# A change to a kernel

A Trainium2 kernel in raw Bass. Each change is traced through the code before it is run; then its result is given, and at the end why.

## The inputs

From the reference program:

~~~python
D_MODEL = 1024
BATCH = 1
SEQ = 512
DEPTH = 2
MEM_LEN = 256
EPS = 1e-6
POS_OFFSET_MAX = 1024
N_GROUPS_MIX = 4
GROUP_W = 256
D_MIX = N_GROUPS_MIX * GROUP_W
MLA_HEADS = 4
MLA_Q_RANK = 256
MLA_KV_RANK = 128
MLA_NOPE = 64
MLA_ROPE = 32
MLA_QK_DIM = MLA_NOPE + MLA_ROPE
MLA_V = GROUP_W // MLA_HEADS
ROPE_THETA = 10000.0
Q_BLOCK = 128
POOL_WINDOWS = (2, 4, 8, 16)
POOL_GROUP = GROUP_W // len(POOL_WINDOWS)
SWA_HEADS = 4
SWA_KV_HEADS = 2
SWA_HEAD_DIM = GROUP_W // SWA_HEADS
SWA_WINDOW = 128
CONV_W = 3
CONV_CH = GROUP_W
A_COLS = MLA_Q_RANK + MLA_KV_RANK + MLA_ROPE
B_COLS = GROUP_W
C_COLS = (SWA_HEADS + 2 * SWA_KV_HEADS) * SWA_HEAD_DIM
D_COLS = 3 * CONV_CH
IN_COLS = A_COLS + B_COLS + C_COLS + D_COLS
XA_HEADS = 4
XA_HEAD_DIM = 64
N_EXPERT_GROUPS = 4
EXPERTS_PER_GROUP = 8
N_EXPERTS = N_EXPERT_GROUPS * EXPERTS_PER_GROUP
TOP_K = 2
D_EXPERT = 256
MOE_BLOCK = 256
kernel_name = "hybrid_parallel_heads_mla_pool_swa_conv_hmoe"
~~~

The reference program's inputs, by name, type and shape:

~~~text
x: float32 [1, 512, 1024]
mem: float32 [1, 256, 1024]
positions: int32 [1, 512]
norm_mix: float32 [2, 1024]
w_in: float32 [2, 1024, 1952]
mla_g_cq: float32 [2, 256]
mla_w_uq: float32 [2, 256, 384]
mla_g_ckv: float32 [2, 128]
mla_w_ukv: float32 [2, 128, 512]
mla_g_q: float32 [2, 96]
mla_g_k: float32 [2, 96]
pool_w: float32 [2, 4, 64, 64]
pool_scale: float32 [2, 256]
swa_g_q: float32 [2, 64]
swa_g_k: float32 [2, 64]
swa_sinks: float32 [2, 4]
conv_w: float32 [2, 3, 256]
conv_b: float32 [2, 256]
mix_out_norm: float32 [2, 1024]
w_mix_out: float32 [2, 1024, 1024]
norm_xa: float32 [2, 1024]
norm_mem: float32 [2, 1024]
xa_w_q: float32 [2, 1024, 256]
xa_w_kv: float32 [2, 1024, 512]
xa_g_q: float32 [2, 64]
xa_g_k: float32 [2, 64]
xa_w_o: float32 [2, 256, 1024]
norm_ffn: float32 [2, 1024]
w_group: float32 [2, 1024, 4]
b_group: float32 [2, 4]
w_expert: float32 [2, 1024, 32]
b_expert: float32 [2, 32]
w_gate: float32 [2, 32, 1024, 256]
w_up: float32 [2, 32, 1024, 256]
w_down: float32 [2, 32, 256, 1024]
~~~

## The kernel

This version passes the check below. Parts that the changes do not touch are left out, as marked.

~~~python
from contextlib import ExitStack
from itertools import cycle
import concourse.bass as bass
from concourse import mybir
import math
import numpy as np
ALU = mybir.AluOpType
ACT = mybir.ActivationFunctionType
F32 = mybir.dt.float32
F32R = mybir.dt.float32r
BF16 = mybir.dt.bfloat16
I32 = mybir.dt.int32
U32 = mybir.dt.uint32
AX_X = mybir.AxisListType.X
P = 128
SEQ = 512
D = 1024
DEPTH = 2
KD = D // P
NT = SEQ // P
# ... lines 21 to 23 left out
GW = 256
HD = 64
QK = 96
ROPE = 32
# ... lines 28 to 35 left out
NG = 4
MIX_ORDER = (0, 1, 3, 2)
NE = 32
EPG = NE // NG
FF = 256
SLOTS = 64
PAIRS = NE // 2
OVF = 16
SORTED = 2 * SEQ + SLOTS
HALVES = 2
NEG = -1e30
BIG = 1e30
HALF = P // 2
# ... lines 49 to 80 left out
        for half in range(2):
# ... lines 82 to 103 left out
    shape = (DEPTH, PAIRS, 2, P, 2, KD // 2, FF)
# ... lines 105 to 113 left out
        self.job = {}
        self.order = []
    def use(self, name, bank, frees=1):
        self.full[bank] += 1
        self.job[name] = (bank, self.full[bank], self.free[bank])
        self.free[bank] += frees
        self.order.append(name)
# ... lines 121 to 128 left out
    kind, _, pair, _ = unit
# ... lines 130 to 146 left out
def dense_plan(units):
# ... lines 148 to 183 left out
    def mix(t, *items):
        for k in items:
            b.use(("mix", t, *MIX_ITEMS[k]), next(ring))
# ... lines 187 to 286 left out
    route(2)
# ... lines 288 to 298 stand in the diff
    for b in (head, step, tail):
        back = b is not head
        b.use(("gu",), 4, frees=2)
        if not back:
            for k in range(2):
# ... lines 304 to 319 stand in the diff
    xa_kv_ready=2 * NM, x_ssq=2, x_rstd=2, xn_ready=NT, hT_ready=2 * NT, hT1_ready=2 * NT, hT2_ready=2 * NT,
# ... lines 321 to 333 stand in the diff
    head, step, tail = moe_plans()
    ctx = ExitStack()
    with ctx:
# ... lines 337 to 339 left out
        E_BYTES = 3 * 8192
        wgu = [at(f"wgu{s}", [P, 2, 2, KD // 2, 2, FF], F32, 2 * s * E_BYTES) for s in range(2)]
        wdn = [at(f"wdn{s}", [P, 2, 2, D], F32, 2 * s * E_BYTES + 32768) for s in range(2)]
# ... lines 343 to 351 left out
        sqC_ = at("sqC_", [P, 2, SEQ], F32, E_BYTES)
        sqP = at("sqP", [P, 2, SEQ], F32, E_BYTES + 10240)
        windowed = [at("windowed0", [P, SEQ], F32, E_BYTES + 14336), at("windowed1", [P, SEQ], F32, E_BYTES + 4096)]
        sqS = at("sqS", [P, 2, SEQ], F32, E_BYTES + 16384)
        sqM = at("sqM", [P, 2, SEQ], F32, E_BYTES + 20480)
# ... lines 357 to 380 left out
        X = at("X", [P, NT, D], F32, o)
# ... lines 382 to 397 left out
        sqA = at("sqA", [P, 3, SEQ], F32, o + 6144)
# ... lines 399 to 405 left out
        rt = at("rt", [P, 16, NT * NE], F32, o + 8192)
# ... lines 407 to 413 left out
        yhi = at("yhi", [P, 2, D], F32R, late)
        diag = at("diag", [P, 2 * NT, P], F32, late + 4096)
        ranked = at("ranked", [P, 2 * NT, P], F32, late + 12288)
        ylo = at("ylo", [P, 2, D], F32R, late + 8192)
# ... lines 418 to 421 left out
        comb = at("comb", [P, 4, 512], F32, late + 4096)
# ... lines 423 to 428 left out
        Wt = at("Wt", [P, 2, SEQ], F32R, late)
# ... lines 430 to 433 left out
        hhT = at("hhT", [P, 2, P], F32, late + 6144)
        late += 7168
        assert late == o - 8192
        def small(name, shape, dt=F32):
            nonlocal o
            n = int(np.prod(shape[1:])) * (2 if dt == BF16 else 4)
            got = at(name, shape, dt, o)
            o += -(-n // 32) * 32
            return got
# ... lines 443 to 447 left out
        ones16 = small("ones16", [P, P], BF16)
        iota = small("iota", [P, SEQ])
        ones = small("ones", [P, 2])
# ... lines 451 to 473 left out
        stat = small("stat", [P, 32])
        rsq_h = small("rsq_h", [P, 32])
        rsq_t = small("rsq_t", [P, 32])
# ... lines 477 to 483 stand in the diff
        rC = small("rC", [P, NT, 8])
        ssqA = small("ssqA", [P, NT, 8])
# ... lines 486 to 492 stand in the diff
        sink_e = small("sink_e", [P, 2, 4])
# ... lines 494 to 499 left out
        slot_0 = small("slot_0", [P, 1])
        slot = small("slot", [P, 1])
        ws = small("ws", [P, PAIRS])
        wsq = small("wsq", [P, 1])
        M16 = small("M16", [P, NT, NE], BF16)
# ... lines 505 to 507 left out
        ps = ctx.enter_context(nc.psum_tensor("ps", [P, 8, 512], F32))
        S = {n: ctx.enter_context(nc.semaphore(n)) for n in (*LAYER_COUNTS, *MOE_COUNTS)}
# ... lines 510 to 516 left out
        sem = lambda n: ctx.enter_context(nc.semaphore(n))
# ... lines 518 to 523 left out
        comb_kept, comb_added = map(sem, ("comb_kept", "comb_added"))
# ... lines 525 to 527 left out
        def done(l, name, n):
            return l * LAYER_COUNTS[name] + n
        def mdone(l, p, name, n):
            return (l * PAIRS + p) * MOE_COUNTS[name] + n
        def mjob(l, p, name):
            first = isinstance(p, int) and p == 0
# ... lines 534 to 560 left out
        def freed(name):
            return bank_free[dense.job[name][0]]
        def mfreed(name):
            return moe_free[(step if name in step.job else head if name in head.job else tail).job[name][0]]
        def wait_apart(eng, semaphore, value):
            eng.wait_ge(semaphore, value)
            eng.sem_inc(waited, 1)
# ... lines 568 to 591 left out
        def _(sp):
# ... lines 593 to 619 left out
            for l in range(DEPTH):
# ... lines 621 to 665 left out
                with sp.If(n_ovf > 0):
                    multiplied(l, PAIRS - 2, ("down", 1))
                    with sp.Fori(0, n_ovf) as q:
# ... lines 669 to 671 left out
                        row, j = l * PAIRS + e // 2, e % 2
                        for half in range(2):
                            sp.dma_start(wgu[0][:, half, 0].rearrange("p c u n -> p (c u n)"),
                                         expert_rows(wgu_d[half], row, j)).then_inc(ovf_w, 16)
                        sp.dma_start(wdn[0][:, 0].rearrange("p c n -> p (c n)"),
                                     expert_rows(wd_d, row, j)).then_inc(ovf_w, 16)
                    wait_apart(sp, ovf_pe, (before + n_ovf) * OVF_PE)
                multiplied(l, PAIRS - 2, ("down", 1))
# ... lines 680 to 690 stand in the diff
        def _(pool):
# ... lines 692 to 715 left out
            combined, scaled = nc.gpsimd.tensor_tensor, nc.gpsimd.tensor_scalar
            def row(i):
                return rt[:, i, 0:NE]
            table, low = rt[:, 2, 0:4 * OVF], rt[:, 2, 4 * OVF:5 * OVF]
            expert, first, second, split = (table[:, k * OVF:(k + 1) * OVF] for k in range(4))
# ... lines 721 to 769 left out
            for l in range(DEPTH):
# ... lines 771 to 790 stand in the diff
        @block.scalar
        def _(act):
            def copy(dst, src, scale=1.0):
                return nc.scalar.activation(dst, src, ACT.Copy, scale=scale)
# ... lines 795 to 815 left out
            def exponentials(l, unit, u, pr):
                kind, t, _, nk = unit
# ... lines 818 to 847 left out
            for l in range(DEPTH):
# ... lines 849 to 1062 left out
                for t in range(NT):
                    copy(xhi[:, t], X[:, t], scale=rstd_x[:, t:t + 1]).then_inc(S["xhi_ready"], 1)
                act.wait_ge(S["exp_arg"], done(l, "exp_arg", 1))
                nc.scalar.activation(rt[:, 10, 0:NT * NG], rt[:, 10, 0:NT * NG], ACT.Exp)
                nc.scalar.activation(rt[:, 11, 0:NT], rt[:, 11, 0:NT], ACT.Exp)
# ... lines 1068 to 1075 stand in the diff
                    return act.value_load(spans[0:1, bass.ds(e, 1)], min_val=0, max_val=2 * SEQ)
                def from_first(j, s0):
                    copy(xw[:, :, j, 0:SLOTS], xgT[:, :, bass.ds(s0, SLOTS)])
# ... lines 1079 to 1085 left out
                def first_windows(chunks, signal):
# ... lines 1087 to 1090 left out
                    act.nop().then_inc(S[signal], 1)
                def windows_second(p):
                    act.drain()
                    for j in range(2):
# ... lines 1095 to 1103 stand in the diff
                        wait_apart(act, S["G_used"], done(l, "G_used", 2))
                        for j in range(2):
                            from_first(j, first_spans[j])
                    for c in range(0, KD, 2):
                        bank = mfull(act, l, 0, ("sorted", half, c))
                        copy(xgT[:, c, half * SEQ:(half + 1) * SEQ], bank, scale=gains[:, 2, c:c + 1]
                             ).then_inc(mfreed(("sorted", half, c)), 1)
# ... lines 1111 to 1115 left out
                def step_(p, parity, ahead):
# ... lines 1117 to 1136 left out
                    for h in range(2):
                        bank, n, _ = mjob(l, p, ("down", h))
# ... lines 1139 to 1177 left out
        def _(dve):
# ... lines 1179 to 1182 left out
            def mean_eps(dst, src, n):
                ts(dst, src, 1.0 / n, EPS, ALU.mult, ALU.add)
# ... lines 1185 to 1231 left out
            def normalised(l, unit, u, pr):
                kind, _, _, nk = unit
# ... lines 1234 to 1249 left out
            def turned(l, unit, u, pt):
                if turned_banks(unit) == 2:
                    bank = full(dve, l, ("T", unit, 1))
                    w = turned_width(unit)
                    nc.vector.tensor_copy(pt[:, u % 2, 512:512 + w], bank[:, 0:w]).then_inc(freed(("T", unit, 1)), 1)
            def output_gained(l, unit):
                kind, t = unit[:2]
                c = {"mla": 4, "swa": 6}[kind]
                bank = emptied(dve, l, ("O", kind, t))
                tt(yT[:, c:c + 2, t * P:(t + 1) * P], bank[:, 0:2 * P].rearrange("p (c m) -> p c m", c=2),
# ... lines 1260 to 1271 stand in the diff
                    g, h = MIX_ITEMS[k]
                    bank = full(dve, l, ("mix", t, g, h))
                    xh = X[:, t, h * 512:(h + 1) * 512]
                    stt(xh, bank, rstdY[:, g, t:t + 1], xh, ALU.mult, ALU.add).then_inc(freed(("mix", t, g, h)), 1)
# ... lines 1276 to 1285 left out
            def is_first(out_, code, n, op):
                shape = [P, NT, n]
# ... lines 1288 to 1299 left out
            for w in range(4):
                rows = slice((w % 2) * HALF, (w % 2 + 1) * HALF)
                nc.vector.memset(inv_w[rows, w // 2:w // 2 + 1], 1.0 / WINDOWS[w])
                nc.vector.memset(inv_n[rows, w // 2, :], float(WINDOWS[w]))
            def positions_turned():
# ... lines 1305 to 1332 left out
                for c in range(2):
                    stt(inv_n[:, c], iota[:, 0:16], 1.0, inv_n[:, c], ALU.add, ALU.min)
# ... lines 1335 to 1340 stand in the diff
                dve.wait_ge(gains_in, (l + 1) * 16)
                for i in range(l, NM):
                    for h in range(2):
                        bank = full(dve, l, ("memT", i, h))
                        g = gains[:, 3, 4 * h:4 * h + 4].unsqueeze(2).to_broadcast([P, 4, P])
                        tt(hmT[:, 4 * h:4 * h + 4, i * P:(i + 1) * P], bank.rearrange("p (c m) -> p c m", c=4), g,
                           ALU.mult).then_inc(freed(("memT", i, h)), 1)
# ... lines 1348 to 1498 left out
                def pool_out(m):
                    bank = emptied(dve, l, ("pool", m))
                    ts(yT[:, m], bank, pool_s[:, 2 + m:3 + m], None, ALU.mult).then_inc(freed(("pool", m)), 1)
                    signal("yP_ready")
                def key_transposed(t):
                    bank = full(dve, l, ("kAT", t))
                    ts(kTA[0:QK, :, t * P:(t + 1) * P], bank[0:QK].rearrange("p (h m) -> p h m", h=4),
                       g_qk[0:QK, 1:2], None, ALU.mult).then_inc(freed(("kAT", t)), 1)
                    signal("kAT_ready")
                def sums_taken(job):
# ... lines 1509 to 1522 stand in the diff
                        pooled(0)
# ... lines 1524 to 1641 left out
                def r32(i):
                    return rt[:, i].rearrange("p (t e) -> p t e", t=NT)
# ... lines 1644 to 1671 left out
                shape = [P, 2, NT, NE]
# ... lines 1673 to 1681 left out
                def row(i):
                    return rt[:, i, 0:NE]
# ... lines 1684 to 1693 left out
                by_half = "p (g t e) -> p g t e"
                ranked_from = bank[:, 0:NT * NE].rearrange(by_half, g=HALVES, e=NE)
                counted = bank[:, NT * NE:]
                n_lists = HALVES * NE
                nc.vector.tensor_tensor_scan(rt[:, 4, 1:n_lists], counted[:, 0:n_lists - 1],
                                             rt[:, 2, NT:NT + n_lists - 1], 0.0, ALU.add, ALU.add)
                dve.drain()
                lists = rt[:, 4, 0:n_lists].rearrange("p (g e) -> p g e", g=HALVES)
# ... lines 1702 to 1708 stand in the diff
                    stt(xlo[:, t], X[:, t], rstd_x[:, t:t + 1], xhi[:, t].bitcast(F32), ALU.mult, ALU.subtract)
                    signal("xlo_ready")
                def one_hot(t):
# ... lines 1712 to 1717 left out
                    stt(hot, iota[:], place[:, 1, t:t + 1], hot.bitcast(F32), ALU.is_equal, ALU.add)
# ... lines 1719 to 1730 stand in the diff
                        ts(xgT[:, c, half * SEQ:(half + 1) * SEQ], bank, gains[:, 2, c:c + 1], None,
                           ALU.mult).then_inc(mfreed(("sorted", half, c)), 1)
# ... lines 1733 to 1770 left out
                def placed():
                    shape = [P, 2 * NT, P]
                    tt(diag[:], ident[:].unsqueeze(1).to_broadcast(shape),
                       flat(srel).unsqueeze(2).to_broadcast(shape), ALU.mult)
                    nc.vector.memset(all_ones, 1.0)
# ... lines 1776 to 1792 stand in the diff
                    dve.drain()
                    stt(Wt[:, parity], places[:, 1], slot[:], W1[:], ALU.is_equal, ALU.add)
                    dve.drain()
                    ts(slot[:], slot[:], float(P), None, ALU.add)
                    signal("Wt_ready")
# ... lines 1798 to 1814 stand in the diff
                        slot_weights()
                        dve.wait_ge(S["places_ready"], done(l, "places_ready", 2))
                        spread(parity)
                    for h in range(2):
                        dve.wait_ge(S["yhi_ready"], mdone(l, p, "yhi_ready", h + 1))
                        bank = ps[:, step.job["down", h][0], :]
                        c = slice(h * 512, (h + 1) * 512)
                        stt(ylo[:, parity, c], bank, ws[:, bass.ds(p, 1)], yhi[:, parity, c].bitcast(F32),
                            ALU.mult, ALU.subtract).then_inc(mfreed(("down", h)), 1)
# ... lines 1824 to 1826 left out
                one_hot(1)
# ... lines 1828 to 1840 stand in the diff
                placed()
                chosen(rank_k, rank)
# ... lines 1843 to 1850 left out
                step_(PAIRS - 1, 1, True)
# ... lines 1852 to 1860 stand in the diff
                    ts(srel[:], srel[:], -float(NE * SLOTS), None, ALU.add)
                    with dve.Fori(0, n_ovf) as q:
# ... lines 1863 to 1897 left out
                        for part in range(2):
                            dve.wait_ge(ovf_pe, tile * OVF_PE + 5 + part)
                            for n in range(4 * part, 4 * part + 4):
                                xh = X[:, n // 2, (n % 2) * 512:(n % 2 + 1) * 512]
# ... lines 1902 to 1905 left out
        def _(pe):
# ... lines 1907 to 1913 left out
            def filled(name):
                return bank_full[dense.job[name][0]]
            def mbank_of(l, p, name):
                bank, _, before = mjob(l, p, name)
                pe.wait_ge(moe_free[bank], before + 1)
                return ps[:, bank, :]
            def mfilled(name):
                return moe_full[(step if name in step.job else head if name in head.job else tail).job[name][0]]
# ... lines 1922 to 2025 left out
            def sums(bank, n, sq, tiles):
                for t in tiles:
                    last = mm(bank[:, n:n + 1], sq[:, t * P:(t + 1) * P], ones[:, 0:1], start=True, stop=True)
                    n += 1
                return last
            pe.wait_ge(ident_ready, 1)
            for l in range(DEPTH):
# ... lines 2033 to 2065 left out
                for i in range(NM):
# ... lines 2067 to 2070 left out
                    last.then_inc(filled(("kxT", i)), 1)
# ... lines 2072 to 2074 left out
                for t in range(NT):
                    pe.wait_ge(S["qC_ready"], done(l, "qC_ready", t + 1))
                    bank = bank_of(l, ("cT", t))
                    for c in range(3):
# ... lines 2079 to 2090 stand in the diff
                channels(l, ("B", 0), ring1, 0, (("stA",), latent_sums))
                def heads(t):
# ... lines 2093 to 2095 left out
                    mm(bank[:, 0:384], cqT[:, 1, q], w_uq[:, 1, :], start=False, stop=True
                       ).then_inc(filled(("qA", t)), 1)
                    bank = bank_of(l, ("kvA", t))
                    mm(bank, cqT[:, 2, q], w_ukv[:], start=True, stop=True).then_inc(filled(("kvA", t)), 1)
# ... lines 2100 to 2114 left out
                def between(n):
# ... lines 2116 to 2141 left out
                    if n == 7:
                        channels(l, ("D", 4), ring0, P)
                        pe.wait_ge(S["sqS_joined"], done(l, "sqS_joined", 1))
                        bank = bank_of(l, ("stY", 0))
                        sums(bank, 8, sqS[:, 0], range(NT))
                    if n == 8:
                        pe.wait_ge(S["sqP_joined"], done(l, "sqP_joined", 1))
                        pooled_bank = ps[:, dense.job["stY", 0][0], :]
                        def pooled_sums(_, c):
                            if c < NT:
                                last = sums(pooled_bank, c, sqP[:, 0], [c])
# ... lines 2153 to 2176 stand in the diff
                        mix(0, 4, 5, 6, 7)
                def mix(t, *items):
                    for k in items:
                        g, h = MIX_ITEMS[k]
                        if k == 0:
                            pe.wait_ge(S["yO_ready"], done(l, "yO_ready", NT))
                        if k == 3:
                            pe.wait_ge(S["yO_ready"], done(l, "yO_ready", NT + t + 1))
                        bank = bank_of(l, ("mix", t, g, h))
                        w = (ring1, ring0)[h]
                        for j in range(2):
                            c = 2 * g + j
                            last = mm(bank, yT[:, c, t * P:(t + 1) * P], w[:, c, 0:512], start=j == 0, stop=j == 1)
                        last.then_inc(filled(("mix", t, g, h)), 1)
# ... lines 2191 to 2223 left out
                def project(t, h):
# ... lines 2225 to 2230 left out
                    last.then_inc(filled(("wo", t, h)), 1)
                def route(t):
                    pe.wait_ge(S["hT2_ready"], done(l, "hT2_ready", 2 * t + 2))
                    bank = bank_of(l, ("route", t))
                    for c in range(KD):
                        last = mm(bank[:, 0:36], hT[:, c, t * P:(t + 1) * P], w_rt[:, c, :],
# ... lines 2237 to 2247 stand in the diff
                mix(1, 2, 3, 4, 5, 6, 7)
                query(0)
# ... lines 2250 to 2296 left out
                per = NT // HALVES
                for t in range(NT):
                    first = t // per * per
                    for j in range(first, t + 1):
                        mm(bank[:, t * NE:(t + 1) * NE], (earlier16 if j == t else ones16)[:], M16[:, j, :],
# ... lines 2302 to 2309 stand in the diff
                    half, inner = t // per, t % per
                    wait_apart(pe, S["xhi_ready"], done(l, "xhi_ready", t + 1))
# ... lines 2312 to 2317 left out
                    for c in range(KD):
# ... lines 2319 to 2321 left out
                        last = mm(bank, xlo[:, t, c::KD], hot, start=False, stop=inner == per - 1)
                        if inner == per - 1:
# ... lines 2324 to 2336 stand in the diff
                    pe.wait_ge(S["place_ready"], done(l, "place_ready", 1))
                    for k in range(2):
                        bank = mbank_of(l, 0, ("places", k))
                        mm(bank, all_ones, diag[:, NT * k:NT * (k + 1), :], start=True, stop=True
                           ).then_inc(mfilled(("places", k)), 1)
# ... lines 2342 to 2348 left out
                def step_(p, parity, back):
                    first = isinstance(p, int) and p == 0
# ... lines 2351 to 2355 left out
                    for c in range(KD):
                        if first and c == KD // 2:
                            pe.wait_ge(S["xw_ready"], mdone(l, 0, "xw_ready", 1))
                        if c % (KD // 2) == 0:
                            pe.wait_ge(gu_in[parity][2 * c // KD], uses_before(l, p, parity) * 16 + 16)
                        for j in range(2):
                            r = slice(j * SLOTS, (j + 1) * SLOTS)
                            last = mm(bank[r], xw[:, c, j, 0:SLOTS], wgu[parity][:, 2 * c // KD, j, c % (KD // 2)],
# ... lines 2364 to 2374 stand in the diff
                    bank = mbank_of(l, p, ("hhT",))
                    for c in range(2):
# ... lines 2377 to 2383 stand in the diff
                    pe.wait_ge(S["hhT_ready"], mdone(l, p, "hhT_ready", 1))
# ... lines 2385 to 2394 stand in the diff
                    step_(2 * i + 1, 1, True)
# ... lines 2396 to 2399 left out
                before = pe.value_load(ovf[0:1, 1:2], min_val=0, max_val=DEPTH * OVF)
# ... lines 2401 to 2407 stand in the diff
                        wait_apart(pe, ovf_dve, tile * OVF_DVE + 1)
# ... lines 2409 to 2461 left out
~~~

## The check

Each version is built for the chip and then run in the instruction-level simulator with its race detector on. The run must end, and the outputs must be finite and agree with the reference within bounds. A version can fail by a data race, a semaphore race, a deadlock, NaN or inf, wrong values, a read of memory that it has not written, or a refusal by the build. The simulator fills memory that was never written with NaN and refuses most reads of bytes that still belong to an earlier tile.

## Change 1, to the kernel above

~~~diff
--- before.py
+++ after.py
@@ -288,11 +288,15 @@
     route(3)
     b.use(("rank",), 1)
     return b
-LAST_ORDER = (0, 2, 4, 6, 1, 3, 5, 7)
-BY_POOL = (0, 4, 1)
+WINDOW = SLOTS // 2
+ROUNDS = ((2, 1), (0, 3), (1, 2))
+BACK_BANKS = {(2, 0): 0, (1, 0): 1, (0, 0): 2, (3, 0): 3, (2, 1): 5, (1, 1): 7, (0, 1): 2, (3, 1): 3}
+LAST_ORDER = ((0, 0), (3, 0), (1, 0), (2, 0), (1, 1), (3, 1), (0, 1), (2, 1))
+BY_POOL = ((0, 0), (2, 0), (0, 1))
+def row_place(quarter):
+    return quarter % 2, quarter // 2 * WINDOW
 def moe_plans():
     head, step, tail = Banks(), Banks(), Banks()
-    back_banks = (0, 1, 2, 3, 5)
     for half in range(HALVES):
         for c in range(KD):
             head.use(("sorted", half, c), (c + KD // 2) % KD)
@@ -304,16 +308,15 @@
                 b.use(("places", k), k)
             b.use(("wslot",), 2)
         if back:
-            for n in range(5):
-                b.use(("comb", n), back_banks[n])
+            for half in range(2):
+                for t in (2, 1, 0, 3):
+                    b.use(("comb", (t, half)), BACK_BANKS[t, half])
         b.use(("hhT",), 4)
-        if back:
-            for n in range(5, 8):
-                b.use(("comb", n), back_banks[n - 5])
         for h in range(2):
             b.use(("down", h), 6 + h, frees=2)
-    for k, n in enumerate(LAST_ORDER):
-        tail.use(("last comb", n), back_banks[k % 5])
+    for half in range(2):
+        for t in (2, 1, 0, 3):
+            tail.use(("last comb", (t, half)), BACK_BANKS[t, half])
     return head, step, tail
 LAYER_COUNTS = dict(
     mem_ssq=1, mem_rstd=1, hmT_ready=2 * NM, kx_squared=NM, kx_ready=NM,
@@ -321,13 +324,13 @@
     uC_copied=NT, uC_reduced=NT, qC_ready=NT, cT_ready=2 * NT, sqA_ready=3, cqT_ready=3,
     sA_ready=1, u_ready=2, u_free=2, pooled_ready=2, qkA_copied=NT,
     qkA_ready=NT, qAT_ready=NT, kAT_ready=NT, c_ready=2, z_done=2, yD_ready=2,
-    sqP_ready=2, sqS_joined=1, sqP_joined=1, sqC_ready=2, sqO_ready=2 * NT, yP_ready=2, yC_ready=2, yO_ready=2 * NT,
+    sqP_ready=2, sqA_joined=1, sqS_joined=1, sqP_joined=1, sqM_joined=3, sqC_joined=1, sqC_ready=2, sqO_ready=2 * NT, yP_ready=2, yC_ready=2, yO_ready=2 * NT,
     max_ready=14, p_ready=14, pn_ready=14, x1_updated=NT, x2_updated=NT, G_ready=NT, G_used=2,
     xgT_act=KD, xgT_dve=KD, xw_half=1, spans_ready=1, params_free=1, place_ready=1, ranked_ready=1, places_ready=2, ws_ready=1, rank_read=1, rank_kept=1,
     qx_ready=NT, qx_squared=NT, xq_ssq=NT, qx_reduced=NT, qxT_ready=NT, oTx_ready=NT, lg_ready=NT,
     xhi_ready=NT, xlo_ready=NT, x_final=NT, M_ready=1, exp_arg=1, exp_done=1, route_ready=1, layer_done=1,
 )
-MOE_COUNTS = dict(gu_half=1, xw_ready=1, Wt_ready=1, silu_ready=1, hh_ready=1, hhT_ready=1, yhi_ready=2, ylo_ready=2)
+MOE_COUNTS = dict(gu_half=1, one_window=4, xw_ready=1, Wt_ready=1, silu_ready=1, hh_ready=1, hhT_ready=1, yhi_ready=2, ylo_ready=2)
 def build(nc, a, out):
     units = attention_units()
     dense = dense_plan(units)
@@ -477,7 +480,6 @@
         ssq_x = small("ssq_x", [P, NT])
         ssq_q = small("ssq_q", [P, NT])
         lg = small("lg", [P, NT, 36])
-        ssqG = small("ssqG", [P, NG, NT])
         rstd_x = small("rstd_x", [P, NT])
         ssq_kr = small("ssq_kr", [P, NT])
         sA = small("sA", [P, NT, 2])
@@ -486,7 +488,7 @@
         rope_t = small("rope_t", [P, 4, ROPE])
         stat6 = small("stat6", [P, 24])
         mem_s = small("mem_s", [P, 2, NM])
-        ssqY = small("ssqY", [P, 8, NT])
+        ssqY = small("ssqY", [P, NG, NT])
         rstdY = small("rstdY", [P, NG, NT])
         neg_max = small("neg_max", [P, 2, 4])
         den = small("den", [P, 2, 4])
@@ -680,11 +682,10 @@
             n_ovf = sp.value_load(ovf[0:1, 0:1], min_val=0, max_val=OVF - 1)
             with sp.If(n_ovf > 0):
                 sp.wait_ge(S["layer_done"], DEPTH + 1)
-            for t in (1, 2, 0, 3):
-                if t > 0:
-                    sp.wait_ge(S["x_final"], t)
-                if t != 1 and t != 3:
-                    sp.wait_ge(comb_added, 2 if t == 2 else 3)
+            for t, finals, added in ((3, 1, 0), (1, 2, 0), (2, 3, 2), (0, 3, 3)):
+                sp.wait_ge(S["x_final"], finals)
+                if added:
+                    sp.wait_ge(comb_added, added)
                 sp.dma_start(out_d[:, t], X[:, t]).then_inc(x_out, 16)
             sp.wait_ge(x_out, NT * 16)
         @block.gpsimd
@@ -771,20 +772,29 @@
                 wait_apart(pool, S["layer_done"], l + 1)
                 load(w_uq[:], lay("mla_w_uq", l).rearrange("l (c p) n -> p (l c) n", p=P))
                 load(w_ukv[:], lay("mla_w_ukv", l).rearrange("l p n -> p (l n)"))
+                def joined(squares, cols, signal):
+                    combined(squares[:, 0, cols], squares[:, 0, cols], squares[:, 1, cols], ALU.add)
+                    pool.drain()
+                    pool.nop().then_inc(S[signal], 1)
+                wait_apart(pool, S["sqA_ready"], done(l, "sqA_ready", 2))
+                joined(sqA, slice(0, SEQ), "sqA_joined")
                 wait_apart(pool, S["sqO_ready"], done(l, "sqO_ready", NT))
-                combined(sqS[:, 0], sqS[:, 0], sqS[:, 1], ALU.add)
-                pool.drain()
-                pool.nop().then_inc(S["sqS_joined"], 1)
+                joined(sqS, slice(0, SEQ), "sqS_joined")
                 wait_apart(pool, S["sqP_ready"], done(l, "sqP_ready", 2))
-                combined(sqP[:, 0], sqP[:, 0], sqP[:, 1], ALU.add)
-                pool.drain()
-                pool.nop().then_inc(S["sqP_joined"], 1)
+                joined(sqP, slice(0, SEQ), "sqP_joined")
+                wait_apart(pool, S["sqO_ready"], done(l, "sqO_ready", NT + 2))
+                joined(sqM, slice(0, 2 * P), "sqM_joined")
+                wait_apart(pool, S["sqC_ready"], done(l, "sqC_ready", 2))
+                joined(sqC_, slice(0, SEQ), "sqC_joined")
+                for t in range(2, NT):
+                    wait_apart(pool, S["sqO_ready"], done(l, "sqO_ready", NT + t + 1))
+                    joined(sqM, slice(t * P, (t + 1) * P), "sqM_joined")
                 wait_apart(pool, S["params_free"], l + 2)
                 overflow_table()
                 if l == DEPTH - 1:
                     for k, n in enumerate(BY_POOL):
                         wait_apart(pool, comb_kept, k + 1)
-                        xh = X[:, n // 2, (n % 2) * 512:(n % 2 + 1) * 512]
+                        xh = X[:, n[0], n[1] * 512:(n[1] + 1) * 512]
                         combined(xh, comb[:, k], xh, ALU.add)
                         pool.drain()
                         pool.nop().then_inc(comb_added, 1)
@@ -1068,8 +1078,8 @@
                 act.drain()
                 act.nop().then_inc(S["exp_done"], 1)
                 act.wait_ge(S["rank_read"], done(l, "rank_read", 1))
-                copy(rt[:, 0:2].rearrange("p a b -> p (a b)")[:, 0:NT * NE + HALVES * NE],
-                     ps[:, dense.job["rank",][0], 0:NT * NE + HALVES * NE]).then_inc(freed(("rank",)), 1)
+                copy(rt[:, 0:2].rearrange("p a b -> p (a b)"),
+                     ps[:, dense.job["rank",][0], 0:2 * NT * NE]).then_inc(freed(("rank",)), 1)
                 act.drain()
                 act.nop().then_inc(S["rank_kept"], 1)
                 def first_span(e):
@@ -1095,9 +1105,9 @@
                         from_second(j, second_span(2 * p + j))
                     act.drain()
                     act.nop().then_inc(S["xw_ready"], 1)
-                wait_apart(act, S["spans_ready"], done(l, "spans_ready", 1))
                 for half in range(HALVES):
                     if half == 1:
+                        wait_apart(act, S["spans_ready"], done(l, "spans_ready", 1))
                         first_spans = [first_span(j) for j in range(2)]
                         second_spans = [second_span(j) for j in range(2)]
                         act.wait_ge(S["xgT_dve"], done(l, "xgT_dve", KD // 2))
@@ -1260,12 +1270,9 @@
                    g_out[:, c:c + 2].unsqueeze(2).to_broadcast([P, 2, P]), ALU.mult).then_inc(freed(("O", kind, t)), 1)
                 signal("yO_ready")
             def group_rstd(first, n):
-                v = ssqY[:].rearrange("p (g m) t -> p g m t", m=2)
                 g = slice(first, first + n)
                 dve.drain()
-                tt(ssqG[:, g], v[:, g, 0], v[:, g, 1], ALU.add)
-                dve.drain()
-                mean_eps(stat[:, 0:NT * n], ssqG[:, g].rearrange("p g t -> p (g t)"), GW)
+                mean_eps(stat[:, 0:NT * n], ssqY[:, g].rearrange("p g t -> p (g t)"), GW)
                 rsqrt(rstdY[:, g].rearrange("p g t -> p (g t)"), stat[:, 0:NT * n], NT * n)
             def mixed(l, t, *items):
                 for k in items:
@@ -1335,6 +1342,10 @@
                 dve.drain()
                 nc.vector.reciprocal(inv_n[:], inv_n[:])
                 ts(past[:, 0:7], iota[:, 1:8], float(SLOTS), None, ALU.mult)
+                for quarter in (1, 2):
+                    j, first_slot = row_place(quarter)
+                    rows = slice(quarter * WINDOW, (quarter + 1) * WINDOW)
+                    ts(slot_0[rows], slot_0[rows], float(j * SLOTS + first_slot - quarter * WINDOW), None, ALU.add)
                 ts(descending[:], iota[:, 0:NE], -1.0, 2.0 * NE, ALU.mult, ALU.add)
                 dve.drain()
             for l in range(DEPTH):
@@ -1509,14 +1520,12 @@
                     bank = full(dve, l, ("stY", job))
                     if job == 0:
                         nc.vector.tensor_copy(ssqY[:, 0], bank[:, 0:NT])
-                        last = nc.vector.tensor_copy(ssqY[:, 6], bank[:, 8:8 + NT])
+                        last = nc.vector.tensor_copy(ssqY[:, 3], bank[:, 8:8 + NT])
                     if job == 1:
-                        nc.vector.tensor_copy(ssqY[:, 2:4], bank[:, 0:8].rearrange("p (c t) -> p c t", c=2))
-                        last = nc.vector.tensor_copy(ssqY[:, 4:6, 0:3],
-                                                     bank[:, 8:14].rearrange("p (c t) -> p c t", c=2))
+                        nc.vector.tensor_copy(ssqY[:, 1], bank[:, 0:NT])
+                        last = nc.vector.tensor_copy(ssqY[:, 2, 0:3], bank[:, NT:NT + 3])
                     if job == 2:
-                        last = nc.vector.tensor_copy(ssqY[:, 4:6, 3:4],
-                                                     bank[:, 0:2].rearrange("p (c t) -> p c t", c=2))
+                        last = nc.vector.tensor_copy(ssqY[:, 2, 3:4], bank[:, 0:1])
                     last.then_inc(freed(("stY", job)), 1)
                 def before_sums(n):
                     if n == 0:
@@ -1702,7 +1711,11 @@
                 tt(rt[:, 5].rearrange(by_half, g=HALVES, e=NE), ranked_from,
                    lists.unsqueeze(2).to_broadcast([P, HALVES, NT // HALVES, NE]), ALU.add)
                 signal("rank_read")
-                rank, first_count, counts = r32(0), row(1), rt[:, 1, 2 * NE:3 * NE]
+                rank = r32(0)
+                count_0, count_1, first_tile, third_tile = (rt[:, 1, k * NE:(k + 1) * NE] for k in range(4))
+                kept_0, kept_1, room, over_0 = (rt[:, 9, k * NE:(k + 1) * NE] for k in range(4))
+                start_0, start_1, base_1 = (rt[:, 4, k * NE:(k + 1) * NE] for k in range(3))
+                counts = first_tile
                 chosen(dest, r32(5), slice(0, NT // HALVES))
                 def low_part(t):
                     dve.wait_ge(S["xhi_ready"], done(l, "xhi_ready", t + 1))
@@ -1719,12 +1732,37 @@
                     signal("G_ready")
                 def list_spans():
                     dve.wait_ge(S["rank_kept"], done(l, "rank_kept", 1))
-                    ts(rt[:, 4, n_lists:n_lists + NE], first_count, float(SLOTS), None, ALU.min)
-                    tt(counts, first_count, rt[:, 1, NE:2 * NE], ALU.add)
-                    tt(rank[:, 2:4], rank[:, 2:4], first_count.unsqueeze(1).to_broadcast([P, 2, NE]), ALU.add)
+                    ts(kept_0, first_tile, float(WINDOW), -float(WINDOW), ALU.is_gt, ALU.mult)
+                    stt(kept_1, third_tile, float(WINDOW), count_1, ALU.add, ALU.min)
+                    dve.drain()
+                    stt(kept_0, kept_0, float(SLOTS), count_0, ALU.add, ALU.min)
+                    dve.drain()
+                    ts(room, kept_0, -1.0, float(SLOTS), ALU.mult, ALU.add)
+                    tt(over_0, count_0, kept_0, ALU.subtract)
+                    dve.drain()
+                    tt(kept_1, kept_1, room, ALU.min)
+                    dve.drain()
+                    ts(base_1, kept_1, -1.0, float(SLOTS), ALU.mult, ALU.add)
                     dve.drain()
                     nc.vector.tensor_copy(spans, rt[:, 4, 0:3 * NE])
                     signal("spans_ready")
+                def slot_ranks():
+                    by_list = [P, HALVES, NT // HALVES, NE]
+                    limit = rt[:, 9, 0:2 * NE].rearrange("p (g e) -> p g e", g=HALVES).unsqueeze(2).to_broadcast(by_list)
+                    jump = rt[:, 9, 2 * NE:4 * NE].rearrange("p (g e) -> p g e", g=HALVES).unsqueeze(2).to_broadcast(by_list)
+                    moved = rt[:, 5].rearrange(by_half, g=HALVES, e=NE)
+                    tt(moved, rt[:, 0].rearrange(by_half, g=HALVES, e=NE), limit, ALU.is_ge)
+                    tt(count_1, count_1, kept_1, ALU.subtract)
+                    ts(count_0, over_0, float(SLOTS), None, ALU.add)
+                    tt(start_0, start_0, room, ALU.subtract)
+                    tt(start_1, start_1, kept_1, ALU.add)
+                    dve.drain()
+                    tt(moved, moved, jump, ALU.mult)
+                    tt(rank[:, 2:4], rank[:, 2:4], base_1.unsqueeze(1).to_broadcast([P, 2, NE]), ALU.add)
+                    tt(counts, count_0, count_1, ALU.add)
+                    dve.drain()
+                    tt(rank, rank, r32(5), ALU.add)
+                    dve.drain()
                 def sorted_gain(half):
                     for c in range(1, KD, 2):
                         bank = mfull(dve, l, 0, ("sorted", half, c))
@@ -1776,17 +1814,20 @@
                     nc.vector.tensor_copy(slot[:], slot_0[:])
                     signal("place_ready")
                 def ranks_shown():
-                    for j in range(2):
-                        half = slice(j * SLOTS, (j + 1) * SLOTS)
-                        shape = [P, 2 * NT, SLOTS]
-                        tt(ranked[:, :, half], iota[:, 0:SLOTS].unsqueeze(1).to_broadcast(shape),
+                    for quarter in range(4):
+                        _, first_slot = row_place(quarter)
+                        shape = [P, 2 * NT, WINDOW]
+                        tt(ranked[:, :, quarter * WINDOW:(quarter + 1) * WINDOW],
+                           iota[:, first_slot:first_slot + WINDOW].unsqueeze(1).to_broadcast(shape),
                            flat(rank_k).unsqueeze(2).to_broadcast(shape), ALU.is_equal)
                     signal("ranked_ready")
                 def slot_weights():
                     bank = mfull(dve, l, 0, ("wslot",))
                     w = bank[:, 0:NE].rearrange("p (a j) -> p j a", j=2)
-                    nc.vector.tensor_copy(ws[0:HALF], w[0:HALF, 0])
-                    nc.vector.tensor_copy(ws[HALF:P], w[HALF:P, 1]).then_inc(mfreed(("wslot",)), 1)
+                    for quarter in range(4):
+                        rows = slice(quarter * WINDOW, (quarter + 1) * WINDOW)
+                        last = nc.vector.tensor_copy(ws[rows], w[rows, row_place(quarter)[0]])
+                    last.then_inc(mfreed(("wslot",)), 1)
                     signal("ws_ready")
                 def spread(parity):
                     ts(W1[:], places[:, 0], slot[:], None, ALU.is_equal)
@@ -1798,17 +1839,18 @@
                 def bring_back(p, what, which):
                     for n in which:
                         bank = mfull(dve, l, p, (what, n))
-                        xh = X[:, n // 2, (n % 2) * 512:(n % 2 + 1) * 512]
+                        xh = X[:, n[0], n[1] * 512:(n[1] + 1) * 512]
                         tt(xh, bank, xh, ALU.add).then_inc(mfreed((what, n)), 1)
                 def step_(p, parity, back):
                     if back:
                         spread(parity)
+                        bring_back(p, "comb", ((0, 0), (3, 0)))
                     dve.wait_ge(S["silu_ready"], mdone(l, p, "silu_ready", 1))
                     bank = ps[:, step.job[("gu",)][0], :]
                     tt(hh[:], bank[:, FF:2 * FF], silu[:], ALU.mult).then_inc(mfreed(("gu",)), 1)
                     signal("hh_ready")
                     if back:
-                        bring_back(p, "comb", range(8))
+                        bring_back(p, "comb", ((1, 0), (2, 0), (1, 1), (0, 1), (3, 1), (2, 1)))
                     else:
                         ranks_shown()
                         signal("params_free")
@@ -1828,13 +1870,15 @@
                 low_part(1)
                 chosen(dest, r32(5), slice(NT // HALVES, NT))
                 ts(dest_2[:], dest[:], -float(SEQ), None, ALU.add)
-                list_spans()
+                dve.drain()
                 one_hot(2)
                 low_part(2)
+                list_spans()
                 nc.vector.memset(xgT[:, :, 2 * SEQ:SORTED], 0.0)
                 sorted_gain(0)
                 low_part(3)
                 one_hot(3)
+                slot_ranks()
                 tiles_past()
                 sorted_gain(1)
                 padded_places()
@@ -1852,9 +1896,9 @@
                 if l < DEPTH - 1:
                     bring_back(PAIRS - 1, "last comb", LAST_ORDER)
                 else:
-                    bring_back(PAIRS - 1, "last comb", [n for n in LAST_ORDER[0:NT] if n not in BY_POOL])
-                    for t in range(1, NT):
-                        bring_back(PAIRS - 1, "last comb", LAST_ORDER[NT + t:NT + t + 1])
+                    bring_back(PAIRS - 1, "last comb", ((3, 0), (1, 0)))
+                    for t in (3, 1, 2):
+                        bring_back(PAIRS - 1, "last comb", ((t, 1),))
                         signal("x_final")
                     dve.wait_ge(comb_added, len(BY_POOL))
                 with dve.If(n_ovf > 0):
@@ -2079,12 +2123,12 @@
                         last = flip(bank[:, c * P:(c + 1) * P], qkC[:, t, c * P:(c + 1) * P])
                     last.then_inc(filled(("cT", t)), 1)
                 pe.wait_ge(S["sqA_ready"], done(l, "sqA_ready", 3))
+                pe.wait_ge(S["sqA_joined"], done(l, "sqA_joined", 1))
                 ring1_wait(pe, l, 4)
                 def latent_sums(bank, c):
                     for t in range(2 * c, min(2 * c + 2, NT)):
                         q = slice(t * P, (t + 1) * P)
-                        mm(bank[:, 2 * t:2 * t + 1], sqA[:, 0, q], ones[:, 0:1], start=True, stop=False)
-                        mm(bank[:, 2 * t:2 * t + 1], sqA[:, 1, q], ones[:, 0:1], start=False, stop=True)
+                        mm(bank[:, 2 * t:2 * t + 1], sqA[:, 0, q], ones[:, 0:1], start=True, stop=True)
                         last = mm(bank[:, 2 * t + 1:2 * t + 2], sqA[:, 2, q], ones[:, 0:1], start=True, stop=True)
                         if t == NT - 1:
                             last.then_inc(filled(("stA",)), 1)
@@ -2153,24 +2197,20 @@
                                 if c == NT - 1:
                                     last.then_inc(filled(("stY", 0)), 1)
                         channels(l, ("D", 5), ring0, GW + P, (None, pooled_sums))
-                        pe.wait_ge(S["sqC_ready"], done(l, "sqC_ready", 1))
-                        pe.wait_ge(S["sqO_ready"], done(l, "sqO_ready", NT + 2))
+                        pe.wait_ge(S["sqM_joined"], done(l, "sqM_joined", 1))
                         bank = bank_of(l, ("stY", 1))
-                        sums(bank, 0, sqC_[:, 0], range(NT))
-                        for k in range(2):
-                            sums(bank, 8 + 3 * k, sqM[:, k], range(2))
+                        sums(bank, NT, sqM[:, 0], range(2))
                     if n == 9:
-                        pe.wait_ge(S["sqC_ready"], done(l, "sqC_ready", 2))
-                        pe.wait_ge(S["sqO_ready"], done(l, "sqO_ready", 2 * NT - 1))
-                        bank = ps[:, dense.job["stY", 1][0], :]
-                        sums(bank, NT, sqC_[:, 1], range(NT))
-                        for k in range(2):
-                            last = sums(bank, 10 + 3 * k, sqM[:, k], [2])
-                        last.then_inc(filled(("stY", 1)), 1)
                         ring1_wait(pe, l, 9)
                         pe.wait_ge(S["yP_ready"], done(l, "yP_ready", 2))
+                        mix(0, 0, 1)
+                        pe.wait_ge(S["sqC_joined"], done(l, "sqC_joined", 1))
+                        bank = ps[:, dense.job["stY", 1][0], :]
+                        sums(bank, 0, sqC_[:, 0], range(NT))
+                        pe.wait_ge(S["sqM_joined"], done(l, "sqM_joined", 2))
+                        sums(bank, NT + 2, sqM[:, 0], [2]).then_inc(filled(("stY", 1)), 1)
                         pe.wait_ge(S["yC_ready"], done(l, "yC_ready", 2))
-                        mix(0, 0, 1, 2)
+                        mix(0, 2)
                     if n == 10:
                         mix(0, 3)
                         ring0_wait(pe, l, 8)
@@ -2237,11 +2277,9 @@
                                   start=c == 0, stop=c == KD - 1)
                     last.then_inc(filled(("route", t)), 1)
                 def tail_sums():
-                    pe.wait_ge(S["sqO_ready"], done(l, "sqO_ready", 2 * NT))
+                    pe.wait_ge(S["sqM_joined"], done(l, "sqM_joined", 3))
                     bank = bank_of(l, ("stY", 2))
-                    for k in range(2):
-                        last = sums(bank, k, sqM[:, k], range(3, NT))
-                    last.then_inc(filled(("stY", 2)), 1)
+                    sums(bank, 0, sqM[:, 0], range(3, NT)).then_inc(filled(("stY", 2)), 1)
                 mix(1, 0, 1)
                 tail_sums()
                 transpose_tile(l, 1, 0)
@@ -2302,8 +2340,11 @@
                            start=j == first, stop=j == t)
                 for half in range(HALVES):
                     for j in range(per):
-                        last = mm(bank[:, (NT + half) * NE:(NT + half + 1) * NE], ones16[:], M16[:, half * per + j, :],
-                                  start=j == 0, stop=j == per - 1)
+                        mm(bank[:, (NT + half) * NE:(NT + half + 1) * NE], ones16[:], M16[:, half * per + j, :],
+                           start=j == 0, stop=j == per - 1)
+                for half in range(HALVES):
+                    n = NT + HALVES + half
+                    last = mm(bank[:, n * NE:(n + 1) * NE], ones16[:], M16[:, half * per, :], start=True, stop=True)
                 last.then_inc(filled(("rank",)), 1)
                 pe.wait_ge(S["rank_kept"], done(l, "rank_kept", 1))
                 for t in range(NT):
@@ -2324,13 +2365,24 @@
                             last.then_inc(mfilled(("sorted", half, c)), 1)
                     if inner < per - 1:
                         last.then_inc(S["G_used"], 1)
-                def bring_back(p, what, which, parity):
-                    for n in which:
-                        bank = mbank_of(l, p, (what, n))
-                        w = Wt[:, parity, (n // 2) * P:(n // 2 + 1) * P]
-                        c = slice((n % 2) * 512, (n % 2 + 1) * 512)
-                        mm(bank, w, yhi[:, parity, c], start=True, stop=False)
-                        mm(bank, w, ylo[:, parity, c], start=False, stop=True).then_inc(mfilled((what, n)), 1)
+                def bring_back(p, what, half, rounds, parity):
+                    c = slice(half * 512, (half + 1) * 512)
+                    of = p - 1 if what == "comb" else p
+                    for r in rounds:
+                        if r == 2:
+                            wait_apart(pe, S["one_window"], mdone(l, of, "one_window", 2 * half + 2))
+                        for part, y in enumerate((yhi, ylo)):
+                            for window, t in enumerate(ROUNDS[r]):
+                                first, final = r < 2 and part == 0, r > 0 and part == 1
+                                name = (what, (t, half))
+                                bank = mbank_of(l, p, name) if first else ps[:, BACK_BANKS[t, half], :]
+                                rows = slice(window * HALF, (window + 1) * HALF)
+                                last = mm(bank, Wt[rows, parity, t * P:(t + 1) * P], y[rows, parity, c],
+                                          start=first, stop=final)
+                                if final:
+                                    last.then_inc(mfilled(name), 1)
+                                if r == 0 and part == 1:
+                                    last.then_inc(S["one_window"], 1)
                 def uses_before(l, p, parity):
                     return l * (PAIRS // 2) + (p // 2 if isinstance(p, int) else i + (1 if parity == 0 else 0))
                 def slot_places():
@@ -2364,11 +2416,14 @@
                                       start=c == 0, stop=c == KD - 1)
                         if c == KD // 2 - 1:
                             last.then_inc(S["gu_half"], 1)
+                            if back:
+                                pe.wait_ge(S["ylo_ready"], mdone(l, p, "ylo_ready", 0))
+                                pe.wait_ge(S["Wt_ready"], mdone(l, p, "Wt_ready", 0))
+                                bring_back(p, "comb", 0, (0, 1), 1 - parity)
                     last.then_inc(mfilled(("gu",)), 1)
                     if back:
-                        pe.wait_ge(S["ylo_ready"], mdone(l, p, "ylo_ready", 0))
-                        pe.wait_ge(S["Wt_ready"], mdone(l, p, "Wt_ready", 0))
-                        bring_back(p, "comb", range(5), 1 - parity)
+                        bring_back(p, "comb", 0, (2,), 1 - parity)
+                        bring_back(p, "comb", 1, (0, 1), 1 - parity)
                     else:
                         slot_places()
                     pe.wait_ge(S["hh_ready"], mdone(l, p, "hh_ready", 1))
@@ -2377,7 +2432,7 @@
                         last = flip(bank[:, c * P:(c + 1) * P], hh[:, c::2])
                     last.then_inc(mfilled(("hhT",)), 1)
                     if back:
-                        bring_back(p, "comb", range(5, 8), 1 - parity)
+                        bring_back(p, "comb", 1, (2,), 1 - parity)
                     else:
                         slot_weights()
                     pe.wait_ge(dn_in[parity], uses_before(l, p, parity) * 16 + 16)
@@ -2385,10 +2440,11 @@
                     for h in range(2):
                         bank = mbank_of(l, p, ("down", h))
                         for c in range(2):
-                            for j in range(2):
-                                r = slice(j * SLOTS, (j + 1) * SLOTS)
-                                last = mm(bank[r], hhT[:, c, r], wdn[parity][:, j, c, h * 512:(h + 1) * 512],
-                                          start=c == 0, stop=c == 1)
+                            for quarter in range(4):
+                                j, first_slot = row_place(quarter)
+                                slots = slice(j * SLOTS + first_slot, j * SLOTS + first_slot + WINDOW)
+                                last = mm(bank[quarter * WINDOW:(quarter + 1) * WINDOW], hhT[:, c, slots],
+                                          wdn[parity][:, j, c, h * 512:(h + 1) * 512], start=c == 0, stop=c == 1)
                         last.then_inc(mfilled(("down", h)), 1)
                 step_(0, 0, False)
                 with pe.Fori(0, PAIRS // 2 - 1) as i:
@@ -2401,7 +2457,7 @@
                 pe.wait_ge(S["Wt_ready"], mdone(l, PAIRS, "Wt_ready", 0))
                 for h in range(2):
                     pe.wait_ge(S["ylo_ready"], mdone(l, PAIRS - 1, "ylo_ready", h + 1))
-                    bring_back(PAIRS - 1, "last comb", LAST_ORDER[h * NT:(h + 1) * NT], 1)
+                    bring_back(PAIRS - 1, "last comb", h, range(3), 1)
                 with pe.If(n_ovf > 0):
                     with pe.Fori(0, n_ovf) as q:
                         tile = before + q
~~~

### Trace

1. The hunks in order.
 - Plans: `ROUNDS`, `BACK_BANKS`, tuple names for comb jobs; bank 7 joins the comb banks.
 - Counts: `sqA_joined`, `sqM_joined=3`, `sqC_joined`, `one_window=4`.
 - Small tiles: `ssqG` goes, `ssqY` becomes `[P, NG, NT]`.
 - SP: output order 3, 1, 2, 0.
 - Pool: in-place joins of sqA, sqS, sqP, sqM, sqC_; `BY_POOL` tuples.
 - ACT: 256 columns of rank; `spans_ready` waited at half 1.
 - DVE: `group_rstd`, `slot_0` permuted, `sums_taken`, `list_spans`, `slot_ranks`, `ranks_shown`, `slot_weights`, `bring_back`.
 - PE: latent sums, stY sums, the order of tile 0's mix, tile counts, row-tiled `bring_back`, four-quarter `down`.

2. Row tiles. Does a bank receive two row tiles at once? Half 0, round 0 writes t=2 from rows 0-63 to bank 0 and t=1 from rows 64-127 to bank 1. Round 1 writes t=0 to bank 2 and t=3 to bank 3. Round 2 swaps: t=1 from rows 0-63, t=2 from rows 64-127. The Trainium skill states that different row tiles may not write one bank at the same time. Round 2 first runs `wait_apart(pe, S["one_window"], mdone(l, of, "one_window", 2 * half + 2))`. Round 0's two ylo matmuls add 2 per half, so pair 0 of layer 0 waits for 2 then 4, pair 7 for 30 then 32, pair 15 for 62 then 64. Both increments are needed each time. The `start` flags fall on each bank's first matmul only. Closed.

3. Comb banks and progress. Half 1 uses 5, 7, 2, 3. Bank 2's second job needs (0,0) freed, and DVE frees (0,0) and (3,0) before waiting for `silu_ready`. PE issues half 0's rounds 0 and 1 inside gu, so those fills do not depend on silu. Bank 7 is planned as comb (1,1) before `down` h=1, matching issue order, with `down` keeping `frees=2`. Wt parity p is rewritten by `spread` only after DVE has seen all eight comb fills of the preceding step. No cycle results.

4. Final output. DVE does (3,0), (1,0), then (3,1), (1,1), (2,1), signalling 1, 2, 3. Pool adds (0,0), (2,0), (0,1). SP stores row 3 at 1, row 1 at 2, row 2 at 3 with 2 pool adds, row 0 with 3 adds. Each row has both halves done.

5. Slot geometry. Quarters hold (j, first slot) = (0,0), (1,0), (0,32), (1,32). `slot_0` moves +32 for quarter 1 (32-63 becomes 64-95), -32 for quarter 2, 0 for quarter 3. `down` writes four disjoint 32-partition quadrants, each with its own start. `ws` takes the matching j. These agree.

6. Ranks. Example: count_0=40, first_tile=35 gives kept_0=32, room=32, over_0=8. Rank 32 becomes 64. With kept_1=10, base_1=54, so half 1 occupies 54-63, and its overflow begins at 64+8=72, equal to the new `count_0`. Tile 3 cannot fall below slot 32, because kept_1 is at most third_tile+32. Tile 0 cannot pass slot 31. `start_0 - room` and `start_1 + kept_1` give the corresponding sorted positions. Drains separate the dependent operations. `spans` is copied before `start_0` changes. The hidden uses of rt row 9 decide nothing printed.

7. Rank bank. PE writes columns 0-127, 128-191, then 192-255 with tile 0 and tile 2 counts. ACT copies all 256 into two 128-wide rows. DVE's reads precede `rank_read`. Moving the spans wait on ACT still leaves it before `first_span`. Closed.

8. Joins. sqM's three signals follow sqO counts NT+2, NT+3, NT+4; PE asks for 1, 2, 3. ssqY slots 0, 3, 1, 2 replace pairs (0), (6), (2,3), (4,5), so the groups are pool 0, conv 1, mla 2, swa 3. The sqA wait for 2 rests on hidden producer order.

9. Tile 0's mix at n==9. The former code waited for `sqC_ready` 2, `yP_ready` and `yC_ready` before `mix(0, 0, 1, 2)`. Now `mix(0, 0, 1)` follows only `yP_ready`; `pe.wait_ge(S["yC_ready"], done(l, "yC_ready", 2))` comes after it. Which group is item 1? `w = (ring1, ring0)[h]`, and `ring0_wait(pe, l, 8)` comes only after item 3, so items 0-3 all have h=0. Item 3 waits for the late `yO_ready`, hence mla, group 2. With `MIX_ORDER = (0, 1, 3, 2)` that fits exactly: item 0 pool, item 1 group 1, item 2 swa, item 3 mla. The table `MIX_ITEMS` itself is left out.

10. Group 1 reads `yT[:, c]` with `c = 2 * g + j`, channels 2 and 3. Pool holds 0-1, mla 4-5, swa 6-7, and group 1's sum comes from `sqC_`. So item 1 reads the conv output. Does another wait cover it? `sqM_joined` 1 is posted by Pool before Pool waits for `sqC_ready`, so it carries nothing of that wait. n==8's former `sqC_ready` wait is gone. Item 0's `yO_ready` NT is swa. `yP_ready` 2 would cover it only if the same producer finished conv first; that order is left out. The last D channels, (D,5), are issued only in n==8, just before, so conv output is late. The finding stands on the printed waits.

11. Remaining: moving `stY` 1's fill after two mix items could matter if they share its bank; the ring is left out.

12. Ranking: the row-tiled return and the slot arithmetic are closed by step 2's wait and step 6's sums. The most exposed access is item 1's matmul reading conv channels of `yT` ahead of `yC_ready`, an unordered write and read of SBUF. The forecast is a data race, moderated by the unseen item table and producer order.

Verdict before the run: it fails with a data race (chance of passing: 45 in 100).

### Result

The version passed the check.

## Why change 1 passed

A near version failed with a data race:

~~~text
RaceCondition: Single-core race (core 0)
READ(dest_2_167) without proper synchronization with prior op WRITE(dest_2_167) which is DVE instruction #542, but this READ is only synchronized with DVE instructions through #541.
Prior Instruction I-4725 : DVE TensorScalarPtr out=[dt.float32@dest_2_167_set:[[8, 128], [1, 8]]] in=[dt.float32@dest_166_set:[[8, 128], [1, 8]], -512] op0=AluOpType.add reverse0=False op1=AluOpType.bypass reverse1=False apply_transpose=False is_tensor_scalar_addr=False is_scalar_tensor_tensor=False is_tensor_tensor_scan=False negate_second_output=False 
[cut]
~~~

From that version to this one:

~~~diff
--- before.py
+++ after.py
@@ -331,5 +331,5 @@
     xhi_ready=NT, xlo_ready=NT, x_final=NT, M_ready=1, exp_arg=1, exp_done=1, route_ready=1, layer_done=1,
 )
-MOE_COUNTS = dict(gu_half=1, xw_ready=1, Wt_ready=1, silu_ready=1, hh_ready=1, hhT_ready=1, yhi_ready=2, ylo_ready=2)
+MOE_COUNTS = dict(gu_half=1, one_window=4, xw_ready=1, Wt_ready=1, silu_ready=1, hh_ready=1, hhT_ready=1, yhi_ready=2, ylo_ready=2)
 def build(nc, a, out):
     units = attention_units()
@@ -1871,4 +1871,5 @@
                 chosen(dest, r32(5), slice(NT // HALVES, NT))
                 ts(dest_2[:], dest[:], -float(SEQ), None, ALU.add)
+                dve.drain()
                 one_hot(2)
                 low_part(2)
@@ -2367,5 +2368,8 @@
                 def bring_back(p, what, half, rounds, parity):
                     c = slice(half * 512, (half + 1) * 512)
+                    of = p - 1 if what == "comb" else p
                     for r in rounds:
+                        if r == 2:
+                            wait_apart(pe, S["one_window"], mdone(l, of, "one_window", 2 * half + 2))
                         for part, y in enumerate((yhi, ylo)):
                             for window, t in enumerate(ROUNDS[r]):
@@ -2378,4 +2382,6 @@
                                 if final:
                                     last.then_inc(mfilled(name), 1)
+                                if r == 0 and part == 1:
+                                    last.then_inc(S["one_window"], 1)
                 def uses_before(l, p, parity):
                     return l * (PAIRS // 2) + (p // 2 if isinstance(p, int) else i + (1 if parity == 0 else 0))
~~~

The most exposed place on the evidence is a removed neighbour on the Vector queue. In the kernel before the change `list_spans()` stood directly between `ts(dest_2[:], dest[:], -float(SEQ), None, ALU.add)` and `one_hot(2)`, and its one printed `dve.drain()` separated that write from later reads. The change moves `list_spans()` below `low_part(2)`, so that cover goes; the new `dve.drain()` after the `ts` replaces it.

The near version lacks that drain. Its message names DVE instruction #542, a write of `dest_2` adding -512, which is `-float(SEQ)`. A read of it was synchronized only through #541. The reader is cut off; likely it is in `one_hot(2)`, the next call.

The rule is the checker's, from the message: a read must be synchronized with the earlier write; that a drain on the Vector queue repaired it suggests that this holds within one engine too. The Trainium skill's VectorE page agrees that order on the queue, with its pipeline flush, does not make a same-engine read after write safe. What the near version would do on a chip is not run.

The other large risk, two row tiles in one bank, is closed by `wait_apart(pe, S["one_window"], mdone(l, of, "one_window", 2 * half + 2))`: two increments per half, both required.

The trace in hindsight. Step 9 went wrong, step 10 built on it, and step 12 ranked the result first. It took item 0 as pool and item 1 as conv from `MIX_ORDER`. The printed `if k == 0:` waits for `yO_ready` NT, and step 10 itself calls that swa. So items 0 and 1 are pool and swa, and item 2 is conv, which fits `yP_ready` before `mix(0, 0, 1)` and `yC_ready` before `mix(0, 2)`. The sums agree: `sums_taken` job 0 copies groups 0 and 3, and conv's group 1 comes only in job 1. The passing version therefore shows no second fault there.

No step visited the moved `list_spans()` call or the drain put before `one_hot(2)`. Step 6 looked only at drains inside the rank code.

The recounts in steps 2 and 6 hold: 30 and 32 for pair 7, and 72 in the overflow example.

To carry over. When a call is moved on the Vector queue, check which write-to-read pairs around its old place relied on drains inside it. Before naming a missing wait, identify an item by its entry in the item table; the waits before it only limit what it can be.
